# A change to a kernel

A Trainium2 kernel in Tile for eight cores. Each change is traced through the code before it is run; then its result is given, and at the end why.

## The inputs

From the reference program:

~~~python
D_MODEL = 1024
BATCH = 1
SEQ = 512
DEPTH = 2
N_GROUPS = 4
GROUP_WIDTH = D_MODEL // N_GROUPS
D_MIX = N_GROUPS * GROUP_WIDTH
HEAD_DIM = 64
N_HEADS_G = GROUP_WIDTH // HEAD_DIM
RWKV_LORA = 32
RWKV_DECAY_SCALE = math.exp(-0.5)
RWKV_LNX_EPS = 64e-5
RWKV_IN = 3 * GROUP_WIDTH + 2 * RWKV_LORA
RWKV_COLS = RWKV_IN + GROUP_WIDTH
BRANCH_COLS = 4 * GROUP_WIDTH
W_IN_COLS = RWKV_COLS + 3 * BRANCH_COLS
CONV_WIDTH = 3
MOBA_BLOCK = 256
MOBA_TOPK = 3
MOBA_QBLOCK = 128
RET_CHUNK = 128
REL_BUCKETS = 32
REL_MAX_DIST = 128
NORM_EPS = 1e-6
kernel_name = "hymba_style_rwkv7_conv_moba_retnet_hybrid"
_drawn_inputs = setup_float32
def setup_float32(seed: int = 0) -> dict:
    key = jax.random.key(0)
    ks = jax.random.split(key, 17)
    f32 = jnp.float32
    nrm = lambda k, shape: jax.random.normal(k, shape, f32)
    G, L = GROUP_WIDTH, RWKV_LORA
    return {
        "x": nrm(ks[0], (BATCH, SEQ, D_MODEL)),
        "norm_w": 1.0 + 0.02 * nrm(ks[1], (DEPTH, D_MODEL)),
        "w_in": nrm(ks[2], (DEPTH, D_MODEL, W_IN_COLS)) * D_MODEL ** -0.5,
        "w_out": nrm(ks[3], (DEPTH, D_MIX, D_MODEL)) * D_MIX ** -0.5,
        "rwkv_mu": jax.random.uniform(ks[4], (DEPTH, RWKV_IN), f32),
        "rwkv_w0": 0.5 * nrm(ks[5], (DEPTH, G)),
        "rwkv_w2": nrm(ks[6], (DEPTH, L, G)) * 0.5 * L ** -0.5,
        "rwkv_a0": 0.5 * nrm(ks[7], (DEPTH, G)),
        "rwkv_a2": nrm(ks[8], (DEPTH, L, G)) * 0.5 * L ** -0.5,
        "rwkv_k_k": 0.85 + 0.05 * nrm(ks[9], (DEPTH, G)),
        "rwkv_k_a": 1.0 + 0.05 * nrm(ks[10], (DEPTH, G)),
        "rwkv_r_k": 0.1 * nrm(ks[11], (DEPTH, N_HEADS_G, HEAD_DIM)),
        "rwkv_lnx_w": 1.0 + 0.02 * nrm(ks[12], (DEPTH, G)),
        "rwkv_lnx_b": 0.02 * nrm(ks[13], (DEPTH, G)),
        "conv_w": nrm(ks[14], (DEPTH, CONV_WIDTH, G)) * CONV_WIDTH ** -0.5,
        "rel_bias": 0.5 * nrm(ks[15], (REL_BUCKETS, N_HEADS_G)),
        "final_norm_w": 1.0 + 0.02 * nrm(ks[16], (D_MODEL,)),
    }
def setup_float32(seed=0):
    import zlib
    import numpy as np
    out = dict(_drawn_inputs(seed))
    spreads = {}
    factors = {'rwkv_k_k': 8.0,
     'rwkv_lnx_w': 6.953,
     'rwkv_lnx_b': 6.882,
     'final_norm_w': 8.165,
     'rel_bias': 3.522}
    for name, (base, spread) in spreads.items():
        noise = np.random.default_rng([zlib.crc32(name.encode()), seed]).standard_normal(out[name].shape)
        drawn = base * np.exp(spread * noise) if base else spread * noise
        out[name] = __import__('jax').numpy.asarray(drawn.astype(out[name].dtype))
    for name, factor in factors.items():
        out[name] = (out[name] * factor).astype(out[name].dtype)
    return out
def setup_inputs():
    return {k: jnp.asarray(v).astype(jnp.bfloat16) for k, v in setup_float32(0).items()}
~~~

## The kernel

This version passes the check below. Parts that the changes do not touch are left out, as marked.

~~~python
import math
import ml_dtypes
import numpy as np
import concourse.bass as bass
from concourse import mybir
bf = mybir.dt.bfloat16
f32 = mybir.dt.float32
ACT = mybir.ActivationFunctionType
OP = mybir.AluOpType
GROUPS = [list(range(8))]
T, D, L = 512, 1024, 2
C = 64
DECAY = math.exp(-0.5)
NEG = -1.0e30
NP_ = 14
(MU_R, MU_K, MU_V, MU_L, W0, A0, K_K, K_A, R_K, LNW, LNB, CW0, CW1, CW2) = range(NP_)
def input_shard_spec():
    hd = ("core_b", "hbm")
    return {
        "x": (None, ("core_a", "core_b", "hbm"), None),
        "rwkv_w0": (None, hd),
        "rwkv_w2": (None, None, hd),
# ... lines 23 to 32 left out
def _bucket(d):
    d = np.asarray(d)
    df = np.maximum(d, 1).astype(np.float32)
    large = 16 + (np.log(df / np.float32(16)) / np.float32(math.log(8.0)) * np.float32(16)).astype(np.int32)
    large = np.minimum(large, 31)
    return np.where(d < 16, d, large)
def _pack(parts, rows=128):
    offs, arrs, o = {}, [], 0
    for k, v in parts.items():
        offs[k] = (o, v.shape[1])
        arrs.append(v)
        o += v.shape[1]
    return offs, np.concatenate(arrs, 1).astype(ml_dtypes.bfloat16)
def _consts():
    eye = np.eye(128, dtype=np.float32)
    blk = np.zeros((128, 128), np.float32)
# ... lines 49 to 53 left out
    rw = {
# ... lines 55 to 58 left out
        "scanm": np.tile((np.arange(256) % 64 != 0).astype(np.float32), (128, 1)),
# ... lines 60 to 64 left out
    th = (1.0 / (10000.0 ** np.linspace(0.0, 1.0, 32, dtype=np.float32))).astype(np.float32)
# ... lines 66 to 68 left out
    at = {
        "flip": eye[::-1].copy(),
        "swp": swp,
        "cos": np.concatenate([np.ones((64, T)), cs], 0),
        "sin": np.concatenate([np.zeros((64, T)), sn], 0),
    }
# ... lines 75 to 82 left out
def _decay_tables():
    out = np.zeros((4, 128, T), np.float32)
    s = np.arange(128)[:, None]
    t = np.arange(T)[None, :]
    for h in range(4):
        lg = math.log(1.0 - 2.0 ** (-5.0 - h))
        out[h] = np.where(t >= s, np.exp(lg * np.maximum(t - s, 0)), 0.0)
    return out.reshape(512, T).astype(ml_dtypes.bfloat16)
def kernel(tc, ins, outs):
    nc = tc.nc
    V, S, G, PE = nc.vector, nc.scalar, nc.gpsimd, nc.tensor
    pid = nc.partition_id()
    (co, carr), (ro, rarr), (ao, aarr), oarr = _consts()
    NT = max(rarr.shape[1], aarr.shape[1])
# ... lines 97 to 110 left out
    SYNC = mybir.DependencyInfo(mybir.DependencyClass.Sync, mybir.DependencyReason.DATA)
    with contextlib.ExitStack() as es:
        pool = es.enter_context(tc.sbuf_pool(name="glob", bufs=1))
        dpool = es.enter_context(tc.tile_pool(name="dr", bufs=1, space=bass.MemoryType.DRAM))
        def sb(shape, dt, name):
            return pool.tile(shape, dt, name=name)
# ... lines 117 to 128 left out
        def load_nw(l, eng):
            src = ins["norm_w"][l] if l < 2 else ins["final_norm_w"]
            src = src[0:D]
            src = bass.AP(tensor=src.tensor, offset=src.offset, ap=[[512, 2], [0, 64], [1, 512]])
            return [eng.dma_start(out=nws[l][:], in_=src)]
# ... lines 134 to 136 left out
        K = {k: cst[:, o:o + n] for k, (o, n) in co.items()}
# ... lines 138 to 140 left out
        held = []
        def load_w(l, slots, eng, hold=False):
            wv = ins["w_in"][l].rearrange("(k p) c -> p k c", p=128)
            for q in slots:
                rwo = (0, None, 256, 1088, 512, 1344, 832, 1600, 1856)[q]
                ato = (2112, 3136, 2368, 3392, 2624, 3648, 2880, 3904, 2112)[q]
                if q == 1:
                    base = isat * (ato - 768) + isat * h64 + 768
                else:
                    base = h64 + isat * (ato - rwo) + rwo
                i = eng.dma_start(out=wts[l][:, :, q, :], in_=wv[:, :, bass.ds(base, 64)])
                if hold:
                    held.append(i)
        def load_wo(l):
            wov = ins["w_out"][l].rearrange("(a e c p) n -> e a p c n", a=2, e=2, c=4, p=64)
            for e in range(2):
                for a in range(2):
                    held.append(nc.sync.dma_start(out=wos[l][64 * e:64 * e + 64, 4 * a:4 * a + 4, :], in_=wov[e, a]))
# ... lines 159 to 174 left out
        def late_params():
            for p, v in ((K_K, "rwkv_k_k"), (K_A, "rwkv_k_a"), (LNW, "rwkv_lnx_w"), (LNB, "rwkv_lnx_b")):
                nc.gpsimd.dma_start(out=prow[:, p, :], in_=ins[v][:, :])
            nc.gpsimd.dma_start(out=prow[:, R_K, :], in_=ins["rwkv_r_k"][:, 0, :])
            nc.gpsimd.dma_start(out=prow[:, CW0:CW0 + 3, :], in_=ins["conv_w"][:, :, :])
            S.copy(lw[64:128, :, :], lw[0:64, :, :])
        dect = sb([128, 512], bf, "dect")
        bv = sb([1, 640], bf, "bv")
        bdram = dpool.tile([1, 640], bf, name="bdram")
# ... lines 184 to 188 left out
        cdg = [sb([128, 3, 128], bf, f"cdg{l}") for l in range(L)]
        rblk = [sb([128, 128], bf, f"rblk{l}") for l in range(L)]
        psb0 = tc.psum_pool(name="psb0", bufs=1)
        psb = psb0.__enter__()
        NOSYNC = mybir.DependencyInfo(mybir.DependencyClass.NoSync, mybir.DependencyReason.DATA)
        def prm_cols(psum, lo, hi, after=None):
            pps = psum([128, hi - lo, 2], bf)
            for i in range(lo, hi):
                for th in range(2):
                    m = PE.transpose(pps[64 * th:64 * th + 64, i - lo, :], prow[:, i, :], K["eye"][0:2, 0:2])
                    if after is not None and i == lo and th == 0:
                        tc.add_manual_dep(m.ins, after.ins.name, NOSYNC, reason="behind the first exchange")
            V.tensor_copy(prm[:, lo:hi, :], pps[:])
        def params(plc):
            prm_cols(lambda sh, dt: psb.tile(sh, dt, name="pps", tag="p3"), 0, A0 + 1, plc)
            V.tensor_scalar(omu[:], prm[:, 0:4, :], -1.0, 1.0, OP.mult, OP.add)
            V.tensor_scalar(hwa[:], prm[:, W0:A0 + 1, :], 0.5, None, OP.mult)
        def params2(psum):
            prm_cols(psum, A0 + 1, NP_)
            V.tensor_scalar(hka[:, 0, :], prm[:, K_A, :], 0.5, None, OP.mult)
            V.tensor_scalar(hka[:, 1, :], prm[:, K_A, :], -0.5, 1.0, OP.mult, OP.add)
        def warm(psum, n, rhs=None, after=None):
            wps_ = psum([128, 256])
            if rhs is None:
                rhs = last_pl[0][:].rearrange("p b t -> p (b t)")
            for i in range(n):
                for d in range(2):
                    m = PE.matmul(wps_[64 * d:64 * d + 64, :], lhsT=K["eye"][:, 64 * d:64 * d + 64], rhs=rhs, start=True, stop=True)
                    if after is not None and i + d == 0:
                        tc.add_manual_dep(m.ins, after.ins.name, NOSYNC, reason="filler behind this")
        last_pl = [None]
        def bias_table(psb, plc):
            for i, (a, b) in enumerate(((0, 512), (512, 640))):
                bps = psb.tile([1, 512], f32, name="bps", tag="p2")
                m = PE.matmul(bps[:, 0:b - a], lhsT=rb[:], rhs=oneh[:, a:b], start=True, stop=True)
                tc.add_manual_dep(m.ins, plc.ins.name, NOSYNC, reason="behind the first exchange")
                S.copy(bv[:, a:b], bps[:, 0:b - a])
            nc.gpsimd.dma_start(out=bdram[:], in_=bv[:])
            bsrc = bdram[0:1, 0:512]
            bsrc = bass.AP(tensor=bsrc.tensor, offset=bsrc.offset, ap=[[1, 128], [1, 512]])
            nc.gpsimd.dma_start(out=btab[:], in_=bsrc)
        hT = [sb([128, 8, 4, 64], bf, f"hT{d}") for d in range(2)]
        ymine = sb([128, 512], bf, "ymine")
# ... lines 232 to 235 left out
        QRI = sb([128, 4, 3, 64], bf, "QRI")
        ysq = sb([128, 4, 65], f32, "ysq")
        HPZ = sb([128, 4, 2, 64], f32, "HPZ")
        halo = sb([128, 4], f32, "halo")
        Pt = sb([128, 4, 65], f32, "Pt")
        rsb = sb([128, 512], f32, "rsb")
        qsc = sb([128, 2], f32, "qsc")
        def init_consts():
            V.memset(ysq[:, :, 64:65], 64e-5)
            V.memset(Pt[:, :, 0:1], 1.0)
            V.memset(halo[0:64, :], 0.0)
            V.memset(rsb[0:64, :], 1.0)
            V.memset(qsc[0:64, 0:1], 0.125)
            V.memset(qsc[64:128, 0:1], 1.0)
            V.memset(qsc[0:64, 1:2], 1.0)
            V.memset(qsc[64:128, 1:2], 0.125)
        def rstd(xin, name, psb, split=False):
            junk = pool.tile([128, 512], bf, name="junk", tag="junk")
            junk2 = pool.tile([128, 256], bf, name="junk2", tag="junk2")
            ss = pool.tile([128, 1], f32, name=f"ss{name}")
            nps = psb.tile([128, 1], f32, name="nps", tag="p0")
            if split:
                ss2 = pool.tile([128, 1], f32, name=f"ssb{name}")
# ... lines 259 to 264 left out
            warm(lambda sh: psb.tile(sh, f32, name='wm', tag='p2'), 5, K["eye"].unsqueeze(1).broadcast_to([128, 2, 128]), m)
            rst = pool.tile([128, 1], f32, name=f"rst{name}")
            ms = pool.tile([128, 1], f32, name=f"ms{name}")
# ... lines 268 to 270 left out
        def boundary(xin, nw, name, psb, split=False):
            rst = rstd(xin, name, psb, split)
            xnw = pool.tile([128, 512], bf, name="xnw", tag="xnw")
            V.tensor_tensor(xnw[:], xin[:], nw[:], OP.mult)
            rdg = pool.tile([128, 128], bf, name="rdg", tag="rdg")
            V.tensor_scalar(rdg[:], K["eye"], rst[:], None, OP.mult)
            tps = psb.tile([128, 4, 2, 64], f32, name="tps", tag="p1b")
# ... lines 278 to 280 left out
            for d in range(2):
                pl = pool.tile([128, 4, 64], bf, name=f"pl{d}", tag=f"pl{d}")
# ... lines 283 to 292 left out
            if not split:
                warm(lambda sh: psb.tile(sh, f32, name="wm", tag="p2"), 8, xs[:, 0:256], m2)
            return pls[1][1]
        def hx(k, th):
            return hT[k // 4][:, 4 * th:4 * th + 4, k % 4, :]
        def rwkv(l):
            wt = wts[l]
            def P(i):
                return prm[:, i, l:l + 1]
            with contextlib.ExitStack() as e2:
                wp = e2.enter_context(tc.sbuf_pool(name=f"rw{l}", bufs=1))
                pp = e2.enter_context(tc.psum_pool(name=f"rp{l}", bufs=1))
                def w(name, shape=(128, 256), dt=bf):
                    return wp.tile(list(shape), dt, name=f"{name}_{l}")
                cnt = [0, 0]
                def ps(shape, dt=f32):
                    cnt[0] += 1
                    return pp.tile(shape, dt, name=f"ps{cnt[0]}_{l}", tag=f"b{cnt[0] % 6}")
                def side(shape, dt=f32):
                    cnt[1] += 1
                    return pp.tile(shape, dt, name=f"sd{cnt[1]}_{l}", tag=f"s{cnt[1] % 2}")
                TH = (slice(0, 64), slice(64, 128))
                def proj(wfn, half, p):
                    for k in range(4 * half, 4 * half + 4):
                        for th in range(2):
                            PE.matmul(p[TH[th], :], lhsT=wfn(k), rhs=hx(k, th), start=k == 0, stop=k == 7)
                def side_half(q, half, p):
                    proj(lambda k: wt[:, k, q, :], half, p)
                def mix(p, mi, out):
                    t1 = wp.tile([128, 256], f32, name=f"mx{mi}_{l}")
                    S.activation(t1[:], p[:], ACT.Copy, scale=omu[:, mi, l:l + 1])
                    V.tensor_copy(halo[64:128, mi:mi + 1], p[0:64, 255:256])
                    V.scalar_tensor_tensor(out[:, 1:256], p[:, 0:255], P(mi), t1[:, 1:256], OP.mult, OP.add)
                    V.scalar_tensor_tensor(out[:, 0:1], halo[:, mi:mi + 1], P(mi), t1[:, 0:1], OP.mult, OP.add)
                def v3(t):
                    return t[:].rearrange("p (c t) -> p c t", c=4)
                def dmm(out, lh, rh, start=True, stop=True, cs_=range(4)):
                    for c in cs_:
                        for th in range(2):
                            PE.matmul(out(TH[th], c), lhsT=lh(TH[th], c), rhs=rh(TH[th], c), start=start, stop=stop)
# ... lines 333 to 364 left out
                sq = w("sq")
                S.activation(sq[:], km[:], ACT.Square, scale=P(K_K))
                pb = side([128, 256])
                side_half(3, 0, pb)
                nps = ps([128, 4])
                for c in range(4):
# ... lines 371 to 377 left out
                S.activation(tw[:], wps[:], ACT.Tanh, bias=hwa[:, 0, l:l + 1], scale=0.5)
                side_half(3, 1, pb)
                pc = side([128, 256])
                side_half(5, 0, pc)
                side_half(5, 1, pc)
                sg = w("sg", dt=f32)
# ... lines 384 to 414 left out
                V.scalar_tensor_tensor(nB[:], v3(ab), -0.5, v3(kkn), OP.mult, OP.mult)
                V.tensor_tensor(QRI[:, :, 0, :], v3(kkn), Pt[:, :, 0:64], OP.mult)
                tg, pgc = w("tg"), w("pgc")
                pbs, tcg, pcs, c3 = w("pbs"), w("tcg"), w("pcs"), w("c3")
                S.copy(pbs[:], pb[:])
                cc_ = w("cc", (128, 258))
                cu = w("cu", (128, 258))
                S.copy(cc_[:, 2:258], pc[:])
                pg = side([128, 256])
                side_half(6, 0, pg)
                n1p = ps([128, 4, 64])
                dmm(lambda s, c: n1p[s, c], lambda s, c: QRI[s, c, 0, :], lambda s, c: nB[s, c])
                N1 = w("N1", (128, 4, 64))
                V.tensor_tensor(N1[:], n1p[:], maskl4, OP.mult)
                MK = w("MK", (128, 4, 2, 64))
                kps = ps([128, 4, 2, 64])
                dmm(lambda s, c: kps[s, c], lambda s, c: Kt[s, c], lambda s, c: QRI[s, c, 0:2, :])
                V.tensor_tensor(MK[:], kps[:], mask4, OP.mult)
                ntp = ps([128, 4, 64], bf)
                for c in range(4):
                    for th in range(2):
                        PE.transpose(ntp[TH[th], c, :], N1[TH[th], c, :], ey[TH[th], 64 * th:64 * th + 64])
                NT = w("NT", (128, 4, 64))
                S.copy(NT[:], ntp[:])
                tq = ps([128, 4, 64], bf)
                for c in range(4):
                    for th in range(2):
                        PE.transpose(tq[TH[th], c, :], QRI[TH[th], c, 0, :], ey[TH[th], 64 * th:64 * th + 64])
                X0 = w("X0", (128, 4, 2, 64))
                S.copy(X0[:, :, 0, :], tq[:])
                Vt = w("Vt", (128, 4, 64))
                tv = ps([128, 4, 64])
                vm3 = v3(vm)
                for c in range(4):
                    for th in range(2):
                        PE.matmul(tv[TH[th], c, :], lhsT=vm3[TH[th], c, :], rhs=K["vcen"][TH[th], :], start=True, stop=True)
                S.copy(Vt[:], tv[:])
                side_half(6, 1, pg)
                S.activation(tg[:], pg[:], ACT.Tanh, scale=0.5)
                S.copy(pgc[:], pg[:])
                av = ps([128, 4, 64])
                dmm(lambda s, c: av[s, c], lambda s, c: MK[s, c, 0, :], lambda s, c: Vt[s, c, :])
                Ktok = w("Ktok", (128, 4, 64))
                MB = w("MB", (128, 4, 2, 64))
                def tok_major(dst, src):
                    t_ = ps([128, 4, 64], bf)
                    for c in range(4):
                        for th in range(2):
                            PE.transpose(t_[TH[th], c, :], src[TH[th], c, :], ey[TH[th], 64 * th:64 * th + 64])
                    S.copy(dst, t_[:])
                def arb():
                    ab_ = ps([128, 4, 64])
                    dmm(lambda s, c: ab_[s, c], lambda s, c: nB[s, c], lambda s, c: QRI[s, c, 1, :])
                    V.tensor_tensor(MB[:, :, 0, :], ab_[:], mask4[:, :, 1, :], OP.mult)
                xa = lambda s, c: X0[s, c]
                def apply(lev, xacc, PT_):
                    xpa, xpb = ps([128, 2, 2, 64]), ps([128, 2, 2, 64])
                    na, nb = w(f"Xa{lev}", (128, 2, 2, 64)), w(f"Xb{lev}", (128, 2, 2, 64))
                    for c in range(4):
                        for th in range(2):
                            s = TH[th]
                            o = (xpa, xpb)[c // 2][s, c % 2]
                            PE.matmul(o, lhsT=PT_[s, c, :], rhs=xacc(s, c), start=True, stop=c < 2)
                            if c >= 2:
                                PE.matmul(o, lhsT=ey[s, 64 * th:64 * th + 64], rhs=xacc(s, c), start=False, stop=True)
                    full = slice(0, 128)
                    xo = X0[:, 0:2] if lev == 0 else xprev[0][:]
                    V.tensor_tensor(na[:], xpa[:], xo, OP.add)
                    S.copy(nb[:], xpb[:])
                    xprev[0] = na
                    return lambda s, c: (na, nb)[c // 2][s, c % 2]
                xprev = [None]
                Pn, PT_ = N1, NT
                for lev in range(5):
                    q1 = ps([128, 4, 64])
                    dmm(lambda s, c: q1[s, c], lambda s, c, a=Pn: a[s, c, :], lambda s, c, a=PT_: a[s, c, :])
                    P1 = w(f"P1{lev}", (128, 4, 64))
                    V.tensor_copy(P1[:], q1[:])
                    P0 = None
                    if lev < 4:
                        q0 = ps([128, 4, 64])
                        dmm(lambda s, c: q0[s, c], lambda s, c, a=PT_: a[s, c, :], lambda s, c, a=Pn: a[s, c, :])
                        P0 = w(f"P0{lev}", (128, 4, 64))
                        S.copy(P0[:], q0[:])
                    if lev == 0:
                        S.copy(X0[:, :, 1, :], av[:])
                    xa = apply(lev, xa, PT_)
                    Pn, PT_ = P0, P1
                    if lev == 0:
                        tok_major(Ktok[:], Kt)
                        tok_major(MB[:, :, 1, :], nB)
                    if lev == 1:
                        arb()
                        ph = side([128, 256])
                        side_half(7, 0, ph)
                    if lev == 2:
                        side_half(7, 1, ph)
                        S.copy(cu[:, 2:258], ph[:])
                        pcg = side([128, 256])
                    if lev == 3:
                        side_half(8, 0, pcg)
                xa = apply(5, xa, PT_)
                man.__exit__(None, None, None)
                def ZW(s, c, a):
                    return xa(s, c)[:, a, :]
                hp = ps([128, 4, 64])
                for c in range(4):
                    for th in range(2):
                        s = TH[th]
                        PE.matmul(hp[s, c], lhsT=Ktok[s, c, :], rhs=Vt[s, c, :], start=True, stop=False)
                        PE.matmul(hp[s, c], lhsT=MB[s, c, 1, :], rhs=ZW(s, c, 1), start=False, stop=True)
                gf = ps([128, 4, 2, 64])
                for c in range(4):
                    for th in range(2):
                        s = TH[th]
                        PE.matmul(gf[s, c], lhsT=ZW(s, c, 0), rhs=MB[s, c, :, :], start=True, stop=c < 2)
                        if c >= 2:
                            PE.matmul(gf[s, c], lhsT=ey[s, 64 * th:64 * th + 64], rhs=QRI[s, c, 1:3, :], start=False, stop=True)
                FGa = w("FGa", (128, 2, 2, 64))
                FGb = w("FGb", (128, 2, 2, 64))
                SG = w("SG", (128, 4, 2, 64))
                V.tensor_tensor(FGa[:], gf[:, 0:2], QRI[:, 0:2, 1:3, :], OP.add)
                S.copy(FGb[:], gf[:, 2:4])
                V.tensor_tensor(HPZ[:, :, 0, :], hp[:], Pt[:, :, 64:65].broadcast_to([128, 4, 64]), OP.mult)
                def FG(s, c, a):
                    return (FGa, FGb)[c // 2][s, c % 2, a, :]
                S.copy(SG[:, 1, 0, :], HPZ[:, 0, 0, :])
                g0 = ps([128, 64])
                for th in range(2):
                    PE.matmul(g0[TH[th], :], lhsT=FG(TH[th], 0, 1), rhs=ey[TH[th], 64 * th:64 * th + 64], start=True, stop=True)
                V.tensor_scalar(SG[:, 1, 1, :], g0[:], Pt[:, 0, 64:65], None, OP.mult)
# ... lines 546 to 550 left out
                H1 = TH[1]
                S1 = w("S1", (128, 4, 64))
# ... lines 553 to 558 left out
                GT = w("GT", (128, 3, 64))
                S.copy(GT[H1], gt[H1])
                sa = ps([128, 3, 64])
# ... lines 562 to 564 left out
                def Sx(th, c):
                    return SG[TH[0], c, 0, :] if th == 0 else S1[TH[1], c, :]
                side_half(8, 1, pcg)
                S.activation(tcg[:], pcg[:], ACT.Tanh, scale=0.5)
                S.copy(pcs[:], pcg[:])
                G.tensor_scalar(rblk[l][:], K["blk"], P(R_K), None, OP.mult)
                rk = w("rk")
                G.tensor_tensor(rk[:], rm[:], kp[:], OP.mult)
                G.tensor_scalar(tg[:], tg[:], 1.0, None, OP.add)
                gl, bg = w("gl"), w("bg")
                gs = w("gs")
                G.tensor_tensor(gs[:], tg[:], pgc[:], OP.mult)
                G.tensor_scalar(gl[:], gs[:], P(LNW), 0.5, OP.mult, OP.mult)
                bo = side([128, 256])
                PE.matmul(bo[:], lhsT=rblk[l][:], rhs=rk[:], start=True, stop=True)
                bos = w("bos")
                S.copy(bos[:], bo[:])
                bon = w("bon")
                G.tensor_tensor(bon[:], bos[:], vm[:], OP.mult)
                G.tensor_scalar(bon[:], bon[:], P(LNB), 0.5, OP.add, OP.mult)
                G.tensor_tensor(bg[:], bon[:], gs[:], OP.mult)
                for j in range(3):
                    G.tensor_scalar(cdg[l][:, j, :], K["eye"], P(CW0 + j), None, OP.mult)
                G.tensor_tensor(cu[:, 2:258], cu[:, 2:258], cc_[:, 2:258], OP.mult)
                G.memset(cu[0:64, 0:2], 0.0)
                G.tensor_copy(cu[64:128, 0:2], cu[0:64, 256:258])
                cv = side([128, 256])
                for j in range(3):
                    PE.matmul(cv[:], lhsT=cdg[l][:, j, :], rhs=cu[:, j:j + 256], start=j == 0, stop=j == 2)
                S.activation(c3[:], cv[:], ACT.Copy, scale=0.5)
                G.tensor_tensor(c3[:], c3[:], pbs[:], OP.mult)
                G.tensor_scalar(tcg[:], tcg[:], 1.0, None, OP.add)
                G.tensor_tensor(pcs[:], pcs[:], tcg[:], OP.mult)
                for th in range(2):
                    G.tensor_tensor(ymine[64:128, 256 * th:256 * th + 256], c3[TH[th], :], pcs[TH[th], :], OP.mult)
                yT = ps([128, 4, 64])
                yp = ps([128, 4, 64])
                for c in range(4):
                    for th in range(2):
                        s = TH[th]
                        last = not (th == 0 and c == 0)
                        for o, sw in ((yp[s, c], False), (yT[s, c], True)):
                            terms = [(MK[s, c, 1, :], Vt[s, c, :]), (MB[s, c, 0, :], ZW(s, c, 1))]
                            if last:
                                terms.append((FG(s, c, 0), Sx(th, c)))
                            for n, (a, b) in enumerate(terms):
                                PE.matmul(o, lhsT=b if sw else a, rhs=a if sw else b, start=n == 0, stop=n == len(terms) - 1)
# ... lines 612 to 614 left out
                warm(ps, 6, SG[:, 2:4].rearrange("p c a t -> p (c a t)"))
                yr = w("yr", (128, 4))
                G.tensor_tensor(yr[:], st[:], mhalf[:], OP.pow)
                yg = w("yg", dt=f32)
# ... lines 619 to 623 left out
                warm(ps, 10, yr[:].unsqueeze(2).broadcast_to([128, 4, 64]))
# ... lines 625 to 628 left out
        def attn(l):
            wt = wts[l]
            with contextlib.ExitStack() as e2:
                wp = e2.enter_context(tc.sbuf_pool(name=f"at{l}", bufs=1))
                pp = e2.enter_context(tc.psum_pool(name=f"ap{l}", bufs=1))
                def w(name, shape=(128, 512), dt=bf):
                    return wp.tile(list(shape), dt, name=f"{name}_{l}")
                cnt = [0]
                def ps(shape, dt=f32):
                    cnt[0] += 1
                    return pp.tile(shape, dt, name=f"as{cnt[0]}_{l}", tag=f"b{cnt[0] % 5}")
                hall = lambda k: hT[k // 4][:, :, k % 4, :]
                def projT(q):
                    p = ps([128, 512])
                    for k in range(8):
                        PE.matmul(p[:], lhsT=wt[:, k, 2 * q:2 * q + 2, :].rearrange("p a b -> p (a b)"), rhs=hall(k), start=k == 0, stop=k == 7)
                    return p
# ... lines 646 to 652 left out
                U = slice(64, 128)
                def rot(r, name):
                    sp = ps([128, 512])
                    PE.matmul(sp[U, :], lhsT=K["swp"][U, 64:128], rhs=r[U, :], start=True, stop=True)
                    t1 = w(name + "1")
                    V.tensor_tensor(t1[U, :], r[U, :], K["cos"][U, :], OP.mult)
                    t2 = w(name + "2")
                    V.tensor_tensor(t2[U, :], sp[U, :], K["sin"][U, :], OP.mult)
                    ro = w(name + "3")
                    V.tensor_tensor(ro[U, :], t1[U, :], t2[U, :], OP.add)
                    return ro
# ... lines 664 to 677 left out
                RT = w("RT", (128, 4, 512))
# ... lines 679 to 683 left out
                po = pp.tile([128, 512], f32, name=f"po_{l}", tag="b5")
# ... lines 685 to 699 left out
                PT = w("PT", (128, 4, 512))
# ... lines 701 to 728 left out
        held.append(nc.sync.dma_start(out=tcst[:, NT1:NT], in_=tdram[bass.ds(isat * 128, 128), NT1:NT]))
        load_w(0, [6, 7, 8], nc.sync, hold=True)
        held.append(nc.sync.dma_start(out=dect[:], in_=ddram[bass.ds((pid % 4) * 128, 128), :]))
# ... lines 732 to 736 left out
        for i in held:
            tc.add_manual_dep(i.ins, plc.ins.name, SYNC, reason="after the first exchange starts")
# ... lines 739 to 741 left out
        for l in range(L):
# ... lines 743 to 752 left out
            ops_ = psb.tile([128, 512], f32, name="ops", tag="p1")
# ... lines 754 to 759 left out
            warm(lambda sh: psb.tile(sh, f32, name="wm", tag="p2"), 2, xs[:, 0:256], m)
# ... lines 761 to 785 left out
~~~

## The check

Each version is built for the chip and then run in the instruction-level simulator with its race detector on. The run must end, and the outputs must be finite and agree with the reference within bounds. A version can fail by a data race, a semaphore race, a deadlock, NaN or inf, wrong values, a read of memory that it has not written, or a refusal by the build. The simulator fills memory that was never written with NaN and refuses most reads of bytes that still belong to an earlier tile. Tile gives a tile its slot at its first write; tiles of one tag take their slots in the order in which the code first writes them, while other ready work may be reordered; a deadlock over slots is found when the kernel is built.

## Change 1, to the kernel above

~~~diff
--- before.py
+++ after.py
@@ -315,7 +315,7 @@
                 def proj(wfn, half, p):
                     for k in range(4 * half, 4 * half + 4):
                         for th in range(2):
-                            PE.matmul(p[TH[th], :], lhsT=wfn(k), rhs=hx(k, th), start=k == 0, stop=k == 7)
+                            PE.matmul(p[TH[th]], lhsT=wfn(k), rhs=hx(k, th), start=k == 0, stop=k == 7)
                 def side_half(q, half, p):
                     proj(lambda k: wt[:, k, q, :], half, p)
                 def mix(p, mi, out):
@@ -364,7 +364,9 @@
                 mix(pr, MU_R, rm)
                 sq = w("sq")
                 S.activation(sq[:], km[:], ACT.Square, scale=P(K_K))
-                pb = side([128, 256])
+                pbc = side([128, 2, 256])
+                pgh = side([128, 2, 256])
+                pb, pc, pg, ph = pbc[:, 0], pbc[:, 1], pgh[:, 0], pgh[:, 1]
                 side_half(3, 0, pb)
                 nps = ps([128, 4])
                 for c in range(4):
@@ -377,7 +379,6 @@
                 tw = w("tw", dt=f32)
                 S.activation(tw[:], wps[:], ACT.Tanh, bias=hwa[:, 0, l:l + 1], scale=0.5)
                 side_half(3, 1, pb)
-                pc = side([128, 256])
                 side_half(5, 0, pc)
                 side_half(5, 1, pc)
                 sg = w("sg", dt=f32)
@@ -414,14 +415,16 @@
                 nB = w("nB", (128, 4, 64))
                 V.scalar_tensor_tensor(nB[:], v3(ab), -0.5, v3(kkn), OP.mult, OP.mult)
                 V.tensor_tensor(QRI[:, :, 0, :], v3(kkn), Pt[:, :, 0:64], OP.mult)
+                pbs, tcg, pcs, c3 = w("pbs"), w("tcg"), w("pcs"), w("c3")
                 tg, pgc = w("tg"), w("pgc")
-                pbs, tcg, pcs, c3 = w("pbs"), w("tcg"), w("pcs"), w("c3")
-                S.copy(pbs[:], pb[:])
                 cc_ = w("cc", (128, 258))
                 cu = w("cu", (128, 258))
-                S.copy(cc_[:, 2:258], pc[:])
-                pg = side([128, 256])
                 side_half(6, 0, pg)
+                side_half(6, 1, pg)
+                side_half(7, 0, ph)
+                S.copy(pbs[:], pb)
+                S.copy(cc_[:, 2:258], pc)
+                S.activation(tg[:], pg, ACT.Tanh, scale=0.5)
                 n1p = ps([128, 4, 64])
                 dmm(lambda s, c: n1p[s, c], lambda s, c: QRI[s, c, 0, :], lambda s, c: nB[s, c])
                 N1 = w("N1", (128, 4, 64))
@@ -430,18 +433,18 @@
                 kps = ps([128, 4, 2, 64])
                 dmm(lambda s, c: kps[s, c], lambda s, c: Kt[s, c], lambda s, c: QRI[s, c, 0:2, :])
                 V.tensor_tensor(MK[:], kps[:], mask4, OP.mult)
+                tq = ps([128, 4, 64], bf)
+                for c in range(4):
+                    for th in range(2):
+                        PE.transpose(tq[TH[th], c, :], QRI[TH[th], c, 0, :], ey[TH[th], 64 * th:64 * th + 64])
+                X0 = w("X0", (128, 4, 2, 64))
+                S.copy(X0[:, :, 0, :], tq[:])
                 ntp = ps([128, 4, 64], bf)
                 for c in range(4):
                     for th in range(2):
                         PE.transpose(ntp[TH[th], c, :], N1[TH[th], c, :], ey[TH[th], 64 * th:64 * th + 64])
                 NT = w("NT", (128, 4, 64))
                 S.copy(NT[:], ntp[:])
-                tq = ps([128, 4, 64], bf)
-                for c in range(4):
-                    for th in range(2):
-                        PE.transpose(tq[TH[th], c, :], QRI[TH[th], c, 0, :], ey[TH[th], 64 * th:64 * th + 64])
-                X0 = w("X0", (128, 4, 2, 64))
-                S.copy(X0[:, :, 0, :], tq[:])
                 Vt = w("Vt", (128, 4, 64))
                 tv = ps([128, 4, 64])
                 vm3 = v3(vm)
@@ -449,11 +452,6 @@
                     for th in range(2):
                         PE.matmul(tv[TH[th], c, :], lhsT=vm3[TH[th], c, :], rhs=K["vcen"][TH[th], :], start=True, stop=True)
                 S.copy(Vt[:], tv[:])
-                side_half(6, 1, pg)
-                S.activation(tg[:], pg[:], ACT.Tanh, scale=0.5)
-                S.copy(pgc[:], pg[:])
-                av = ps([128, 4, 64])
-                dmm(lambda s, c: av[s, c], lambda s, c: MK[s, c, 0, :], lambda s, c: Vt[s, c, :])
                 Ktok = w("Ktok", (128, 4, 64))
                 MB = w("MB", (128, 4, 2, 64))
                 def tok_major(dst, src):
@@ -466,7 +464,20 @@
                     ab_ = ps([128, 4, 64])
                     dmm(lambda s, c: ab_[s, c], lambda s, c: nB[s, c], lambda s, c: QRI[s, c, 1, :])
                     V.tensor_tensor(MB[:, :, 0, :], ab_[:], mask4[:, :, 1, :], OP.mult)
+                xprev = [X0[:, 0:2]]
                 xa = lambda s, c: X0[s, c]
+                def square(lev, Pn, PT_):
+                    q1 = ps([128, 4, 64])
+                    dmm(lambda s, c: q1[s, c], lambda s, c: Pn[s, c, :], lambda s, c: PT_[s, c, :])
+                    P1 = w(f"P1{lev}", (128, 4, 64))
+                    V.tensor_copy(P1[:], q1[:])
+                    P0 = None
+                    if lev < 4:
+                        q0 = ps([128, 4, 64])
+                        dmm(lambda s, c: q0[s, c], lambda s, c: PT_[s, c, :], lambda s, c: Pn[s, c, :])
+                        P0 = w(f"P0{lev}", (128, 4, 64))
+                        S.copy(P0[:], q0[:])
+                    return P0, P1
                 def apply(lev, xacc, PT_):
                     xpa, xpb = ps([128, 2, 2, 64]), ps([128, 2, 2, 64])
                     na, nb = w(f"Xa{lev}", (128, 2, 2, 64)), w(f"Xb{lev}", (128, 2, 2, 64))
@@ -477,79 +488,118 @@
                             PE.matmul(o, lhsT=PT_[s, c, :], rhs=xacc(s, c), start=True, stop=c < 2)
                             if c >= 2:
                                 PE.matmul(o, lhsT=ey[s, 64 * th:64 * th + 64], rhs=xacc(s, c), start=False, stop=True)
-                    full = slice(0, 128)
-                    xo = X0[:, 0:2] if lev == 0 else xprev[0][:]
-                    V.tensor_tensor(na[:], xpa[:], xo, OP.add)
+                    V.tensor_tensor(na[:], xpa[:], xprev[0], OP.add)
                     S.copy(nb[:], xpb[:])
-                    xprev[0] = na
+                    xprev[0] = na[:]
                     return lambda s, c: (na, nb)[c // 2][s, c % 2]
-                xprev = [None]
                 Pn, PT_ = N1, NT
+                Pq = square(0, Pn, PT_)
+                av = ps([128, 4, 64])
+                dmm(lambda s, c: av[s, c], lambda s, c: MK[s, c, 0, :], lambda s, c: Vt[s, c, :])
+                S.copy(X0[:, :, 1, :], av[:])
+                side_half(7, 1, ph)
+                rk, gs = w("rk"), w("gs")
+                gl, bg, bon = w("gl"), w("bg"), w("bon")
+                G.tensor_tensor(rk[:], rm[:], kp[:], OP.mult)
+                pcg_, bov = None, None
                 for lev in range(5):
-                    q1 = ps([128, 4, 64])
-                    dmm(lambda s, c: q1[s, c], lambda s, c, a=Pn: a[s, c, :], lambda s, c, a=PT_: a[s, c, :])
-                    P1 = w(f"P1{lev}", (128, 4, 64))
-                    V.tensor_copy(P1[:], q1[:])
-                    P0 = None
-                    if lev < 4:
-                        q0 = ps([128, 4, 64])
-                        dmm(lambda s, c: q0[s, c], lambda s, c, a=PT_: a[s, c, :], lambda s, c, a=Pn: a[s, c, :])
-                        P0 = w(f"P0{lev}", (128, 4, 64))
-                        S.copy(P0[:], q0[:])
-                    if lev == 0:
-                        S.copy(X0[:, :, 1, :], av[:])
+                    nxt = square(lev + 1, *Pq) if lev < 4 else None
                     xa = apply(lev, xa, PT_)
-                    Pn, PT_ = P0, P1
+                    PT_ = Pq[1]
+                    Pq = nxt
                     if lev == 0:
                         tok_major(Ktok[:], Kt)
                         tok_major(MB[:, :, 1, :], nB)
+                        V.tensor_scalar(rblk[l][:], K["blk"], P(R_K), None, OP.mult)
+                        S.copy(pgc[:], pg)
                     if lev == 1:
                         arb()
-                        ph = side([128, 256])
-                        side_half(7, 0, ph)
+                        S.activation(tg[:], tg[:], ACT.Copy, bias=1.0)
+                        S.copy(cu[:, 2:258], ph)
+                        G.tensor_tensor(gs[:], tg[:], pgc[:], OP.mult)
+                        G.tensor_scalar(gl[:], gs[:], P(LNW), 0.5, OP.mult, OP.mult)
+                        G.tensor_tensor(cu[:, 2:258], cu[:, 2:258], cc_[:, 2:258], OP.mult)
+                        G.memset(cu[0:64, 0:2], 0.0)
+                        G.tensor_copy(cu[64:128, 0:2], cu[0:64, 256:258])
+                    if lev >= 1 and lev < 4:
+                        V.tensor_scalar(cdg[l][:, lev - 1, :], K["eye"], P(CW0 + lev - 1), None, OP.mult)
                     if lev == 2:
-                        side_half(7, 1, ph)
-                        S.copy(cu[:, 2:258], ph[:])
-                        pcg = side([128, 256])
+                        pcg_ = side([128, 2, 256])
+                        pcg, bo = pcg_[:, 0], pcg_[:, 1]
+                        side_half(8, 0, pcg)
                     if lev == 3:
-                        side_half(8, 0, pcg)
+                        side_half(8, 1, pcg)
+                        S.activation(tcg[:], pcg, ACT.Tanh, scale=0.5)
                 xa = apply(5, xa, PT_)
-                man.__exit__(None, None, None)
                 def ZW(s, c, a):
                     return xa(s, c)[:, a, :]
+                gfa, gfb = ps([128, 2, 2, 64]), ps([128, 2, 2, 64])
+                FGa = w("FGa", (128, 2, 2, 64))
+                FGb = w("FGb", (128, 2, 2, 64))
+                SG = w("SG", (128, 4, 2, 64))
+                def gfmm(c):
+                    for th in range(2):
+                        s = TH[th]
+                        o = (gfa, gfb)[c // 2][s, c % 2]
+                        PE.matmul(o, lhsT=ZW(s, c, 0), rhs=MB[s, c, :, :], start=True, stop=c < 2)
+                        if c >= 2:
+                            PE.matmul(o, lhsT=ey[s, 64 * th:64 * th + 64], rhs=QRI[s, c, 1:3, :], start=False, stop=True)
+                gfmm(0)
+                gfmm(1)
                 hp = ps([128, 4, 64])
                 for c in range(4):
                     for th in range(2):
                         s = TH[th]
                         PE.matmul(hp[s, c], lhsT=Ktok[s, c, :], rhs=Vt[s, c, :], start=True, stop=False)
                         PE.matmul(hp[s, c], lhsT=MB[s, c, 1, :], rhs=ZW(s, c, 1), start=False, stop=True)
-                gf = ps([128, 4, 2, 64])
-                for c in range(4):
-                    for th in range(2):
-                        s = TH[th]
-                        PE.matmul(gf[s, c], lhsT=ZW(s, c, 0), rhs=MB[s, c, :, :], start=True, stop=c < 2)
-                        if c >= 2:
-                            PE.matmul(gf[s, c], lhsT=ey[s, 64 * th:64 * th + 64], rhs=QRI[s, c, 1:3, :], start=False, stop=True)
-                FGa = w("FGa", (128, 2, 2, 64))
-                FGb = w("FGb", (128, 2, 2, 64))
-                SG = w("SG", (128, 4, 2, 64))
-                V.tensor_tensor(FGa[:], gf[:, 0:2], QRI[:, 0:2, 1:3, :], OP.add)
-                S.copy(FGb[:], gf[:, 2:4])
+                gfmm(2)
+                gfmm(3)
+                V.tensor_tensor(FGa[:], gfa[:], QRI[:, 0:2, 1:3, :], OP.add)
                 V.tensor_tensor(HPZ[:, :, 0, :], hp[:], Pt[:, :, 64:65].broadcast_to([128, 4, 64]), OP.mult)
+                S.copy(FGb[:], gfb[:])
                 def FG(s, c, a):
                     return (FGa, FGb)[c // 2][s, c % 2, a, :]
-                S.copy(SG[:, 1, 0, :], HPZ[:, 0, 0, :])
                 g0 = ps([128, 64])
                 for th in range(2):
                     PE.matmul(g0[TH[th], :], lhsT=FG(TH[th], 0, 1), rhs=ey[TH[th], 64 * th:64 * th + 64], start=True, stop=True)
-                V.tensor_scalar(SG[:, 1, 1, :], g0[:], Pt[:, 0, 64:65], None, OP.mult)
+                S.activation(SG[:, 1, 1, :], g0[:], ACT.Copy, scale=Pt[:, 0, 64:65])
+                V.tensor_copy(SG[:, 1, 0, :], HPZ[:, 0, 0, :])
+                PE.matmul(bo, lhsT=rblk[l][:], rhs=rk[:], start=True, stop=True)
+                cvp = side([128, 256])
+                for j in range(3):
+                    PE.matmul(cvp[:], lhsT=cdg[l][:, j, :], rhs=cu[:, j:j + 256], start=j == 0, stop=j == 2)
+                S.activation(c3[:], cvp[:], ACT.Copy, scale=0.5)
+                S.copy(pcs[:], pcg)
+                S.activation(tcg[:], tcg[:], ACT.Copy, bias=1.0)
+                G.tensor_tensor(c3[:], c3[:], pbs[:], OP.mult)
+                G.tensor_tensor(pcs[:], pcs[:], tcg[:], OP.mult)
+                yT = ps([128, 4, 64])
+                yp = ps([128, 4, 64])
+                def yterm(n, th, c):
+                    s = TH[th]
+                    first = c == 0 and n == 0
+                    last = n == (1 if th == 0 and c == 0 else 2)
+                    a, b = ((lambda: (MK[s, c, 1, :], Vt[s, c, :])), (lambda: (MB[s, c, 0, :], ZW(s, c, 1))), (lambda: (FG(s, c, 0), Sx(th, c))))[n]()
+                    PE.matmul(yp[s, c], lhsT=a, rhs=b, start=first, stop=last, skip_group_check=True)
+                    PE.matmul(yT[s, c], lhsT=b, rhs=a, start=first, stop=last, skip_group_check=True)
+                H1 = TH[1]
+                S1 = w("S1", (128, 4, 64))
+                def Sx(th, c):
+                    return SG[TH[0], c, 0, :] if th == 0 else S1[TH[1], c, :]
                 for j in (1, 2):
                     sp = ps([128, 2, 64])
                     for th in range(2):
                         PE.matmul(sp[TH[th]], lhsT=FG(TH[th], j, 1), rhs=SG[TH[th], j], start=True, stop=True)
                     V.scalar_tensor_tensor(SG[:, j + 1], sp[:], Pt[:, j, 64:65], HPZ[:, j], OP.mult, OP.add)
-                H1 = TH[1]
-                S1 = w("S1", (128, 4, 64))
+                    if j == 1:
+                        V.tensor_tensor(bon[:], bo, vm[:], OP.mult)
+                        G.tensor_scalar(bon[:], bon[:], P(LNB), 0.5, OP.add, OP.mult)
+                        G.tensor_tensor(bg[:], bon[:], gs[:], OP.mult)
+                        for th in range(2):
+                            G.tensor_tensor(ymine[64:128, 256 * th:256 * th + 256], c3[TH[th], :], pcs[TH[th], :], OP.mult)
+                    for c in range(4):
+                        for th in range(2):
+                            yterm(j - 1, th, c)
                 sp = ps([128, 64])
                 PE.matmul(sp[0:64], lhsT=FG(TH[0], 3, 1), rhs=SG[TH[0], 3, 0, :], start=True, stop=True)
                 V.scalar_tensor_tensor(S1[64:128, 0, :], sp[0:64, :], Pt[0:64, 3, 64:65], HPZ[0:64, 3, 0, :], OP.mult, OP.add)
@@ -558,74 +608,33 @@
                     PE.transpose(gt[H1, j, :], SG[H1, j + 1, 1, :], ey[H1, 64:128])
                 GT = w("GT", (128, 3, 64))
                 S.copy(GT[H1], gt[H1])
+                for c in range(1, 4):
+                    yterm(2, 0, c)
                 sa = ps([128, 3, 64])
                 for j in range(3):
                     PE.matmul(sa[H1, j, :], lhsT=GT[H1, j, :], rhs=S1[H1, 0, :], start=True, stop=True)
                 V.tensor_tensor(S1[H1, 1:4, :], sa[H1], SG[H1, 1:4, 0, :], OP.add)
-                def Sx(th, c):
-                    return SG[TH[0], c, 0, :] if th == 0 else S1[TH[1], c, :]
-                side_half(8, 1, pcg)
-                S.activation(tcg[:], pcg[:], ACT.Tanh, scale=0.5)
-                S.copy(pcs[:], pcg[:])
-                G.tensor_scalar(rblk[l][:], K["blk"], P(R_K), None, OP.mult)
-                rk = w("rk")
-                G.tensor_tensor(rk[:], rm[:], kp[:], OP.mult)
-                G.tensor_scalar(tg[:], tg[:], 1.0, None, OP.add)
-                gl, bg = w("gl"), w("bg")
-                gs = w("gs")
-                G.tensor_tensor(gs[:], tg[:], pgc[:], OP.mult)
-                G.tensor_scalar(gl[:], gs[:], P(LNW), 0.5, OP.mult, OP.mult)
-                bo = side([128, 256])
-                PE.matmul(bo[:], lhsT=rblk[l][:], rhs=rk[:], start=True, stop=True)
-                bos = w("bos")
-                S.copy(bos[:], bo[:])
-                bon = w("bon")
-                G.tensor_tensor(bon[:], bos[:], vm[:], OP.mult)
-                G.tensor_scalar(bon[:], bon[:], P(LNB), 0.5, OP.add, OP.mult)
-                G.tensor_tensor(bg[:], bon[:], gs[:], OP.mult)
-                for j in range(3):
-                    G.tensor_scalar(cdg[l][:, j, :], K["eye"], P(CW0 + j), None, OP.mult)
-                G.tensor_tensor(cu[:, 2:258], cu[:, 2:258], cc_[:, 2:258], OP.mult)
-                G.memset(cu[0:64, 0:2], 0.0)
-                G.tensor_copy(cu[64:128, 0:2], cu[0:64, 256:258])
-                cv = side([128, 256])
-                for j in range(3):
-                    PE.matmul(cv[:], lhsT=cdg[l][:, j, :], rhs=cu[:, j:j + 256], start=j == 0, stop=j == 2)
-                S.activation(c3[:], cv[:], ACT.Copy, scale=0.5)
-                G.tensor_tensor(c3[:], c3[:], pbs[:], OP.mult)
-                G.tensor_scalar(tcg[:], tcg[:], 1.0, None, OP.add)
-                G.tensor_tensor(pcs[:], pcs[:], tcg[:], OP.mult)
-                for th in range(2):
-                    G.tensor_tensor(ymine[64:128, 256 * th:256 * th + 256], c3[TH[th], :], pcs[TH[th], :], OP.mult)
-                yT = ps([128, 4, 64])
-                yp = ps([128, 4, 64])
+                warm(ps, 2, SG[:, 2:4].rearrange("p c a t -> p (c a t)"))
                 for c in range(4):
-                    for th in range(2):
-                        s = TH[th]
-                        last = not (th == 0 and c == 0)
-                        for o, sw in ((yp[s, c], False), (yT[s, c], True)):
-                            terms = [(MK[s, c, 1, :], Vt[s, c, :]), (MB[s, c, 0, :], ZW(s, c, 1))]
-                            if last:
-                                terms.append((FG(s, c, 0), Sx(th, c)))
-                            for n, (a, b) in enumerate(terms):
-                                PE.matmul(o, lhsT=b if sw else a, rhs=a if sw else b, start=n == 0, stop=n == len(terms) - 1)
+                    yterm(2, 1, c)
                 S.activation(ysq[:, :, 0:64], yp[:], ACT.Square, scale=0.125)
                 st = w("st", (128, 4), f32)
                 V.tensor_reduce(st[:], ysq[:], mybir.AxisListType.X, OP.add)
-                warm(ps, 6, SG[:, 2:4].rearrange("p c a t -> p (c a t)"))
                 yr = w("yr", (128, 4))
                 G.tensor_tensor(yr[:], st[:], mhalf[:], OP.pow)
+                warm(ps, 8, SG[:, 2:4].rearrange("p c a t -> p (c a t)"))
                 yg = w("yg", dt=f32)
                 V.tensor_tensor(yg[:], yT[:].rearrange("p c t -> p (c t)"), gl[:], OP.mult)
                 rbp = ps([128, 256])
                 for c in range(4):
                     for th in range(2):
                         PE.matmul(rbp[TH[th], 64 * c:64 * c + 64], lhsT=yr[TH[th], c:c + 1].broadcast_to([64, 64]), rhs=ey[TH[th], 64 * th:64 * th + 64], start=True, stop=True)
-                warm(ps, 10, yr[:].unsqueeze(2).broadcast_to([128, 4, 64]))
                 y1 = w("y1")
                 V.tensor_tensor(y1[:], yg[:], rbp[:], OP.mult)
                 for th in range(2):
                     V.tensor_tensor(ymine[0:64, 256 * th:256 * th + 256], y1[TH[th], :], bg[TH[th], :], OP.add)
+                warm(ps, 10, yr[:].unsqueeze(2).broadcast_to([128, 4, 64]))
+                man.__exit__(None, None, None)
         def attn(l):
             wt = wts[l]
             with contextlib.ExitStack() as e2:
~~~

### Trace

1. Hunks in order.
 - `proj` indexes `p[TH[th]]` instead of `p[TH[th], :]`.
 - `pb, pc` become halves of `pbc`, and `pg, ph` halves of `pgh`; the pool tags are `s0`/`s1`.
 - The copies `pbs`, `cc_`, `tg` move; `side_half(6,1)` and `side_half(7,0)` move up.
 - `tq`/`X0` now come before `ntp`/`NT`.
 - `av` moves behind `square(0)`. `square` is split out and runs one level ahead of `apply`.
 - Gate and conv work (`rk`, `gs`, `gl`, `cu`, `cdg`, `rblk`, `tg`) moves into the level loop. `pcg` and `bo` share `pcg_`.
 - `gf` splits into `gfa`/`gfb`. `g0`'s evacuation goes to ScalarE, and `bo` is read by VectorE.
 - `yT`, `yp` are taken before the state chain and filled by `yterm` in three parts with new start flags.
 - `man.__exit__` moves to the end; the warm counts and places change.

2. `proj` on a half. `pbc` is 2 x 256 x 4 = 2048 bytes, one bank. `pb = pbc[:, 0]` has two dims, so `p[TH[th]]` is [64, 256], and a whole [128, 256] tile gives the same. Does the `start` of `pc` at k=0 damage `pb`? It clears the bits of the bank on its quadrants, not the data (the Trainium skill, PSUM page). `side_half(3, 1, pb)` issues k=4..7 before `side_half(5, 0, pc)`, so `pb` has finished accumulating. `pg` likewise ends with `side_half(6, 1, pg)` before `side_half(7, 0, ph)`. For `pcg_`, `side_half(8, 1, pcg)` at lev 3 precedes the `bo` matmul, and `S.copy(pcs[:], pcg)` then reads data that the bit clear left alone. Values hold.

3. Side slots. The order is `pbc`, `pgh`, `pcg_`, `cvp` over two tags. `pcg_` replaces `pbc`, whose last readers are `S.copy(pbs[:], pb)` and `S.copy(cc_[:, 2:258], pc)`, both before the loop. `cvp` replaces `pgh`, whose last readers are the `pgc` copy at lev 0 and the `cu` copy at lev 1. Neither reader needs the new tile, so this rotation closes.

4. New reads. `tg` is written by Tanh, then `S.activation(tg[:], tg[:], ACT.Copy, bias=1.0)`, then read by `gs`. `pgc` is written at lev 0, before `gs` at lev 1. `cdg` j=0..2 is written at lev 1..3, before the `cvp` matmuls. `xprev = [X0[:, 0:2]]` is read at `apply(0)`, after both halves of `X0` are written (`tq` copy and `av` copy). `bon` takes one PSUM input, `bo`, and one SBUF input, on VectorE, which is legal; no GpSimd line here reads PSUM.

5. Square chain. `square(0)` gives (P00, P10). Lev 0 calls `square(1, *Pq)`, applies `NT`, then sets `PT_ = Pq[1]` = P10. At lev 2, `square(3)` runs and P11 is applied. At lev 3, `square(4)` produces only P14. At lev 4, `nxt` is None, P13 is applied and `PT_` becomes P14, which `apply(5)` uses. This matches the earlier sequence.

6. `yterm` flags. `first = c == 0 and n == 0`, so each `th` starts its quadrants once per bank, and c=1..3 at n=0 find clear bits and overwrite. At n=1 and n=2 bits are set and accumulation follows. The th=0, c=0 case has two terms and no third call: `for c in range(1, 4): yterm(2, 0, c)` omits it. `Sx` is defined before use. Correct if the slots stay intact.

7. Slots of the `ps` rotation: `tag=f"b{cnt[0] % 6}"`, `bufs=1`, so the tile six calls later needs the same slot. Let `n1p` be number 0.
 - `kps` 1, `tq` 2, `ntp` 3, `tv` 4.
 - `square(0)`: 5, 6; `av` 7.
 - Lev 0: 8, 9, apply 10, 11, `tok_major` 12, 13.
 - Lev 1: 14, 15, 16, 17, `arb` 18.
 - Lev 2: 19 to 22. Lev 3: 23 (q1 only), 24, 25. Lev 4: 26, 27. `apply(5)`: 28, 29.
 - `gfa` 30, `gfb` 31, `hp` 32, `g0` 33.
 
 Every one of these replaces a tile whose evacuation is written earlier. For example `av` (7) replaces `kps` (1), read by `MK`; `hp` (32) replaces lev 4's xpa (26), read into `na`. No trouble to this point.

8. Continuing: `yT` 34, `yp` 35, `sp` at j=1 36, `sp` at j=2 37, the last `sp` 38, then `gt`, then `sa`. The definition of `gt` is left out. Two original lines, 556 and 557, lie between the printed hunks; they must hold that definition and the `for j` header of the transpose. `gt` is a PSUM transpose output, so if it comes from `ps` it is 39 and `sa` is 40. Then 40 - 34 = 6, so `sa` has the tag of `yT`.

9. Is `yT` free by then? Its first write is `yterm(0, 0, 0)`, in trip j=1 of the state loop, written before `sa`'s matmul, so `yT` takes the slot first. Its last accesses are `yterm(2, 1, c)` and the `yg` product. `yterm(2, 1, c)` reads `Sx(1, c)` = `S1[TH[1], c, :]`. For c=1..3 those bytes come from `V.tensor_tensor(S1[H1, 1:4, :], sa[H1], SG[H1, 1:4, 0, :], OP.add)`. So `sa` waits for the release of `yT`, the release waits for `yterm(2, 1, 1)`, which waits for `S1`, which waits for `sa`. This is a cycle in the data itself; no reordering removes it.

10. Does the hidden `gt` line decide? If `gt` came from `side` instead, `sa` would be 39 and close on `g0` (33). The next `ps` call is then `warm(ps, 2, ...)`, number 40, again on the slot of `yT`, and it is written ahead of `yterm(2, 1, c)` on TensorE. Under program order that waits for ever too; only a reordered filler would escape. The earlier code took `yT` and `yp` after `sa`, so its rotation never crossed a live accumulator.

11. `man` is defined in omitted lines, so what its longer span does is not judged; step 9 does not need it. `skip_group_check` cannot be checked from the printed code, which leaves a small chance of an earlier refusal.

12. Ranking: the slot cycle between `yT` and `sa` is certain on every schedule once `gt` is a `ps` tile, and nearly as firm otherwise through `warm`. No race or wrong value was found ahead of it. The forecast is that the build reports a deadlock over the PSUM slot shared by `yT` and `sa`.

Verdict before the run: it deadlocks (chance of passing: 4 in 100).

### Result

The version deadlocked.

~~~text
concourse.bass_interp.DeadlockException: Deadlock detected!
Tile ps50_0_1010 (needed by I-1011, InstMatmult from kernel.py::615) is waiting for a slot of tag 'b2' of pool 'rp0' (bufs=1); all of that tag's slots are held by ps44_0_947.
If the tiles on a line above must be live at the same time, raise bufs= for their tag or give some of them another tag.
Core 0, ins I-1012, InstMatmult from kernel.py::615 deadlocked waiting for instruction I-1011, InstMatmult from kernel.py::615 to start in instruction I-1012
Core 0, ins I-1013, InstMatmult from kernel.py::615 deadlocked waiting for instruction I-1012, InstMatmult from kernel.py::615 to start in instruction I-1013
Core 0, ins I-1014, InstTensorTensor from kernel.py::616 deadlocked waiting for instruction I-1011, InstMatmult from kernel.py::615 to complete in instruction I-1014
Core 0, ins I-1014, InstTensorTensor from kernel.py::616 deadlocked waiting for instruction I-1012, InstMatmult from kernel.py::615 to complete in instruction I-1014
Core 0, ins I-1016, InstMatmult from kernel.py::216 deadlocked waiting for instruction I-1013, InstMatmult from kernel.py::615 to start in instruction I-1016
Core 0, ins I-1017, InstMatmult from kernel.py::216 deadlocked waiting for instruction I-1016, InstMatmult from kernel.py::216 to start in instruction I-1017
Core 0, ins I-1018, InstMatmult from kernel.py::216 deadlocked waiting for instruction I-1016, InstMatmult from kernel.py::216 to start in instruction I-1018
Core 0, ins I-1018, InstMatmult from kernel.py::216 deadlocked waiting for instruction I-1017, InstMatmu
~~~

## Trying a fix

Steps 8 and 9 found this cycle. In the message, `ps50_0` is `sa`, its first matmul I-1011 at line 615, and `ps44_0` is `yT`; 50 - 44 = 6 gives both `b2`. The accumulators need slots outside the six-tag rotation, which the finished side tiles supply.

~~~diff
--- before.py
+++ after.py
@@ -574,6 +574,6 @@
                 G.tensor_tensor(c3[:], c3[:], pbs[:], OP.mult)
                 G.tensor_tensor(pcs[:], pcs[:], tcg[:], OP.mult)
-                yT = ps([128, 4, 64])
-                yp = ps([128, 4, 64])
+                yT = side([128, 4, 64])
+                yp = side([128, 4, 64])
                 def yterm(n, th, c):
                     s = TH[th]
~~~

`yT` follows `pcg_` and `yp` follows `cvp`; the last readers, `bon` and `c3`, are written before the first `yterm` and need neither accumulator. No printed `side` call follows. Without the two `ps` calls, `sa` becomes 48 and follows `hp`, the fillers and `rbp` follow spent tiles, and no bank is added. The main remaining risk is a fault hidden until now, such as reading `pg` while the `ph` group in its bank is open. Chance of passing: 81 in 100.

The patched version passed the check.

The pass confirms that `yT` and `yp` fit in the side slots, and the risk named in the forecast did not show; the patched version was not run on a chip. The patch cures the cycle. It adds two waits, neither of which closes a cycle: the first `yp` terms wait for `c3`'s read of `cvp`, and the first `yT` terms for `bon`'s read of `bo`.

## Why change 1 failed

The rule that decides is that a tag with `bufs=1` serves one tile until that tile's last use. The rotation in `ps` gives `yT` and `sa` the same tag, and the message names `yT` as the tile that holds the slot. The earlier code took `yT` and `yp` after `sa`, so no tile that feeds their last terms was taken while they were live.

On a chip. The build stops while the instructions are being ordered, so no program exists and nothing reaches a chip.

The trace in hindsight. One detail of step 1 is false and harmless: `rk` is computed just before the level loop, not inside it. Step 9 decided the case, and step 8's count holds: the distance of six is the same in the trace and in the message.

Step 8 rested on the left-out `gt` line. The result bears out its assumption: with `yT` at 44 and `yp` at 45, the `sp` tiles are 46 to 48, so `gt` is 49 and a `ps` tile. Step 10's other branch is moot. Step 11's doubt about `skip_group_check` is also settled, since the patched version passes with it in place.

To carry over. When a change takes a long-lived accumulator earlier from a rotating tag counter, count the later calls up to its last use. With `bufs=1`, a later tile on the same tag that must be written before that last use closes a cycle.
